# A change to a kernel

A Trainium2 kernel in Tile. Each change is traced through the code before it is run; then its result is given, and at the end why.

## The inputs

From the reference program:

~~~python
D_MODEL = 1024
BATCH = 1
SEQ = 1024
DEPTH = 1
CHUNK = 64
N_MIXERS = 3
PLE_DIM = 256
EPS = 1e-6
MLA_HEADS = 16
MLA_Q_LORA = 384
MLA_KV_LORA = 256
MLA_NOPE = 64
MLA_ROPE = 32
MLA_V = 64
MLA_WIDTH = MLA_HEADS * MLA_V
MLA_IN = MLA_Q_LORA + MLA_KV_LORA + MLA_ROPE + MLA_WIDTH
ROPE_THETA = 10000.0
Q_BLOCK = 128
CONV_WIDTH = 3
CONV_DIM = D_MODEL
CONV_IN = 4 * CONV_DIM
MLSTM_HEADS = 4
MLSTM_INNER = 2 * D_MODEL
MLSTM_DV = MLSTM_INNER // MLSTM_HEADS
MLSTM_DK = MLSTM_DV // 2
MLSTM_IN = 2 * MLSTM_HEADS * MLSTM_DK + 3 * MLSTM_INNER + 2 * MLSTM_HEADS
A_DK = 128
A_DV = 128
A_HEADS = D_MODEL // (2 * A_DV)
CONV_K = 4
B_DK = 128
B_DV = 128
B_HEADS = D_MODEL // (2 * B_DV)
ROPE_BASE = 10000.0
N_GROUPS = 8
EXPERTS_PER_GROUP = 8
N_EXPERTS = N_GROUPS * EXPERTS_PER_GROUP
TOP_K = 2
D_EXPERT = 256
A_QK = A_HEADS * A_DK
A_V = A_HEADS * A_DV
A_CONV = 2 * A_QK + A_V
B_QK = B_HEADS * B_DK
B_V = B_HEADS * B_DV
D_MIX = A_V + B_V
D_IN = sum(IN_SIZES)
def setup_inputs(seed=0):
    out = dict(first_inputs(seed))
    for name, value in second_inputs(seed + 1).items():
        if name != "x":
            out[name + "_2"] = value
    return out
def setup_inputs(seed=0):
    import zlib
    import numpy as np
    out = dict(_drawn_inputs(seed))
    spreads = {}
    factors = {'norm_g': 6.865,
     'mla_q_norm': 8.0,
     'mla_kv_norm': 8.0,
     'norm_a_2': 3.854,
     'norm_b_2': 4.569,
     'ffn_norm_2': 2.705,
     'final_norm_2': 2.879}
    for name, (base, spread) in spreads.items():
        noise = np.random.default_rng([zlib.crc32(name.encode()), seed]).standard_normal(out[name].shape)
        drawn = base * np.exp(spread * noise) if base else spread * noise
        out[name] = jnp.asarray(drawn.astype(out[name].dtype))
    for name, factor in factors.items():
        out[name] = (out[name] * factor).astype(out[name].dtype)
    return out
~~~

## The kernel

This version passes the check below. Parts that the changes do not touch are left out, as marked.

~~~python
import math
from contextlib import ExitStack
import numpy as np
import concourse.bass as bass
import concourse.tile as tile
from concourse import mybir
from concourse._compat import with_exitstack
F32 = mybir.dt.float32
F32R = mybir.dt.float32r
I32 = mybir.dt.int32
F16 = mybir.dt.float16
AF = mybir.ActivationFunctionType
OP = mybir.AluOpType
AX = mybir.AxisListType
T = 1024
D = 1024
NB = 8
# ... lines 18 to 21 left out
V_NG, V_QN, V_KVN, V_FN, V_AN, V_FFN, V_CONV, V_INVF, V_SGN = 0, 8, 11, 13, 21, 29, 37, 85, 86
# ... lines 23 to 28 left out
    rest, parts = 2.0 * math.pi, []
    for _ in range(n):
# ... lines 31 to 36 left out
def merge(*threads):
    live = [[0.0, i, g, w] for i, (g, w) in enumerate(threads)]
    while live:
        t = min(live, key=lambda x: (x[0], x[1]))
        try:
            t[0] += next(t[2]) / t[3]
        except StopIteration:
            live.remove(t)
def both(*threads):
    live = [[0.0, i, t[0], t[1]] for i, t in enumerate(threads) if t]
    while live:
        t = min(live, key=lambda x: (x[0], x[1]))
        try:
            n = next(t[2])
            t[0] += n / t[3]
            yield n
        except StopIteration:
            live.remove(t)
def part(g, cost):
    while cost > 0:
        n = next(g)
        cost -= n
        yield n
def lag(g, cost):
    yield cost
    yield from g
class Prog:
# ... lines 64 to 66 left out
        self.wp = ctx.enter_context(tc.tile_pool(name="w", bufs=2))
        self.ps = ctx.enter_context(tc.tile_pool(name="ps", bufs=1, space=bass.MemoryType.PSUM))
        self.n, self.nbufs = 0, {}
    def name(self, s):
        self.n += 1
        return f"{s}_{self.n}"
    def blk(self, tag, bufs, dt=F32, shape=(128, 1024), pool=None):
        pool = pool or self.bp
        bufs = self.nbufs.setdefault((id(pool), tag), bufs)
        return pool.tile(list(shape), dt, tag=tag, bufs=bufs, name=self.name(tag))
    def mm(self, shape=(128, 1024)):
        return self.ps.tile(list(shape), F32, tag="mm", bufs=2, name=self.name("mm"))
    def st(self, shape=(128, 512)):
        return self.ps.tile(list(shape), F32, tag="st", bufs=3, name=self.name("st"))
    def op_(self, shape=(128, 512)):
        return self.ps.tile(list(shape), F32, tag="o", bufs=1, name=self.name("o"))
    def split(self, src, hi, lo, gain=None):
        nc = self.nc
        if gain is None:
            nc.scalar.activation(hi, src, AF.Copy)
            nc.vector.tensor_tensor(lo, src, hi.bitcast(F32), op=OP.subtract)
        else:
            nc.scalar.activation(hi, src, AF.Copy, scale=gain)
# ... lines 90 to 101 stand in the diff
        t.matmul(out, l[0], r[0], start=start, stop=False)
        t.matmul(out, l[0], r[1], start=False, stop=False)
        t.matmul(out, l[1], r[0], start=False, stop=stop)
    def dense_t(self, w, act, ps=None):
        kt = len(act)
        ps = ps if ps is not None else self.mm()
        for k in range(kt):
            for h in range(2):
                s = slice(h * 512, h * 512 + 512)
                self.mm3(ps[:, s], [x[:, k * 128:(k + 1) * 128] for x in w],
                         [x[:, s] for x in act[k]], k == 0, k == kt - 1)
        return ps
# ... lines 114 to 118 left out
    def sum_cols(self, acc):
        nc, x = self.nc, acc[0]
        n = x.shape[1] // 128
        ps = self.st((128, 8))
        for b in range(n):
            nc.tensor.matmul(ps[:, b:b + 1], x[:, b * 128:(b + 1) * 128], self.ones[:, :1], start=True, stop=True)
        cols = self.small((128, n))
        nc.vector.tensor_copy(cols, ps[:, :n])
        return cols
    def small(self, shape, dt=F32, bufs=6):
        return self.cp.tile(list(shape), dt, tag=f"sm{shape[1:]}", bufs=bufs, name=self.name("sm"))
# ... lines 130 to 139 left out
    def rstd(self, ssq, d):
        v = self.small((128, ssq.shape[1]))
        self.nc.vector.tensor_scalar(v, ssq, 1.0 / d, EPS, op0=OP.mult, op1=OP.add)
        return self.rsqrt(v)
    def row(self, col, out=None):
        nc, n = self.nc, col.shape[1]
        r = out if out is not None else (self.blk("row", 2) if n == 8 else self.h5("row1", 2))
        for h in range(0, n, 4):
            ps = self.st((128, 4, 128))
            for b in range(4):
                nc.tensor.transpose(ps[:, b], col[:, h + b:h + b + 1].to_broadcast([128, 128]), self.ident)
            nc.scalar.activation(r[:, h * 128:(h + 4) * 128].rearrange("p (b t) -> p b t", b=4), ps, AF.Copy)
        return r
# ... lines 153 to 156 left out
        self.ident = self.cst[:, C_ID * 128:C_ID * 128 + 128]
# ... lines 158 to 167 left out
    def col(self, v, k=0):
        return self.vec[:, v + k:v + k + 1]
# ... lines 170 to 175 left out
        sn, cs = (self.blk("tab", 2, pool=self.o1) for _ in range(2))
        nc.vector.tensor_copy(ang, pi)
        nc.vector.tensor_scalar(ang, ang, self.col(V_INVF), None, op0=OP.mult)
# ... lines 179 to 186 left out
        nc.scalar.activation(cs, k, AF.Sin, bias=self.halfpi, scale=-1.0)
        nc.scalar.activation(sn, ang, AF.Sin)
        nc.vector.tensor_scalar(sn, sn, self.col(V_SGN), None, op0=OP.mult)
        self.cosT, self.sinT = cs, sn
    def qk0(self, dt=F32):
        return self.blk("qk0", 8, dt, pool=self.o1)
    def phase1(self):
# ... lines 194 to 201 stand in the diff
            hi, lo = self.blk("x", 16, F32R), self.blk("x", 16, F32R)
            self.split(raw, hi, lo, self.col(V_NG, k))
            x.append((hi, lo))
# ... lines 205 to 220 stand in the diff
                nc.vector.tensor_tensor(t1[64:96], ps[64:96], self.cosT[64:96], op=OP.mult)
                nc.vector.tensor_tensor(t2[64:96], ps[96:128], self.sinT[96:128], op=OP.mult)
                nc.vector.tensor_tensor(t1[64:96], t1[64:96], t2[64:96], op=OP.add)
# ... lines 224 to 261 stand in the diff
                    h, l = ((self.qk0(F32R) if b == 0 else self.blk("qk1", 8, F32R)) for _ in range(2))
                    lst[b][0].append(h)
# ... lines 264 to 266 left out
            for hh in range(2):
                self.split(self.krope[64:96], K[b][0][hh][64:96], K[b][1][hh][64:96])
# ... lines 269 to 289 stand in the diff
            wv = W.pop(("v", g))
            v0, v1 = (self.blk("v", 4, shape=(128, 4, 256)) for _ in range(2))
            V[g] = [x[:, i] for x in (v0, v1) for i in range(4)]
            for tb in range(0, 8, 2):
                ps = self.st((128, 2, 256))
                for u in range(2):
                    ts = slice((tb + u) * 128, (tb + u) * 128 + 128)
                    for k in range(2):
                        self.mm3(ps[:, u], [x[:, ts] for x in self.ckv[k]],
                                 [x[:, k * 256:(k + 1) * 256] for x in wv], k == 0, k == 1)
                nc.scalar.activation((v0, v1)[tb // 4][:, tb % 4:tb % 4 + 2], ps, AF.Copy)
                yield 1300
        W = {}
        def loads(p):
            if p < 8:
                W["q", p] = self.wload(a["wq"][p], 384)
                W["k", p] = self.wload(a["wk"][p], 256)
# ... lines 307 to 349 left out
        def before(p):
            yield from prep(p)
            yield from maxima(p)
        def main(p):
# ... lines 354 to 393 left out
            def finish(hf, acc):
                rs = self.st()
# ... lines 396 to 405 stand in the diff
            for n, u in enumerate(units):
# ... lines 407 to 419 left out
        def main2(p):
# ... lines 421 to 423 left out
            yield from last()
            yield from m
# ... lines 426 to 450 stand in the diff
            merge(*th)
        merge((last(), 1))
    def dump(self, name, ap, shape=None):
        if self.dbg:
            d = self.nc.dram_tensor("dbg_" + name, list(shape or ap.shape), F32, kind="ExternalOutput").ap()
            self.nc.sync.dma_start(d, ap)
    def half(self, tag="t", bufs=1, dt=F32, shape=(128, 4, 128)):
        bufs = self.nbufs.setdefault((id(self.bp), tag), bufs)
        return self.bp.tile(list(shape), dt, tag=tag, bufs=bufs, name=self.name(tag))
    def dram(self, shape, name):
        return self.dp.tile(list(shape), F32, name=name)
# ... lines 462 to 468 stand in the diff
    def dense_h(self, w, act):
        ps = self.st()
# ... lines 471 to 473 left out
    def h5(self, tag, bufs=2):
        return self.half(tag, bufs, shape=(128, 512))
# ... lines 476 to 506 stand in the diff
        for m in range(8):
            gs = self.dense_p(self.wload(a["wg"][m], 1024), x1)
            wp = self.wload(a["wp"][m], 256)
            if m == 0:
# ... lines 511 to 517 stand in the diff
                us = self.st()
# ... lines 519 to 533 left out
            nc.vector.tensor_scalar(u, u, self.col(V_FN, m), None, op0=OP.mult)
            nc.sync.dma_start(self.x2_d[m], u)
# ... lines 536 to 542 stand in the diff
        v = self.small((128, 8))
        b = self.sum_cols(sb)
        nc.vector.tensor_tensor(v, r2, r2, op=OP.mult)
# ... lines 546 to 558 stand in the diff
    def conv_mm(self, m):
        nc, a = self.nc, self.a
        w = self.wload(a["w2"][m], 1024)
        ps = self.cps[m] = self.mm()
        for k in range(8):
            for h in range(2):
                x = self.h[h][k]
                self.mm3(ps[:, h * 512:h * 512 + 512], [y[:, k * 128:(k + 1) * 128] for y in w],
                         [x[:, 0], x[:, 1]], k == 0, k == 7)
            yield 1300
    def conv_tile(self, m, cols):
        nc, a = self.nc, self.a
        if m not in self.cps:
            yield from self.conv_mm(m)
# ... lines 573 to 587 stand in the diff
        y, th = self.blk("y", 2, pool=self.px), self.blk("th", 1, pool=self.px)
# ... lines 589 to 592 left out
        nc.scalar.activation(th, y, AF.Tanh, scale=0.5)
        nc.vector.scalar_tensor_tensor(y, th, 1.0, y, op0=OP.add, op1=OP.mult)
# ... lines 595 to 610 left out
        self.later = later
    def u_(self, tag, bufs, pool, dt=F32, shape=(128, 4, 128)):
        bufs = self.nbufs.setdefault((id(pool), tag), bufs)
        return pool.tile(list(shape), dt, tag=tag, bufs=bufs, name=self.name(tag))
# ... lines 615 to 623 stand in the diff
        dt = self.rep[:, None, R_DT:R_DT + 4].to_broadcast([128, 8, 4])
# ... lines 625 to 628 left out
        nc.scalar.activation(t, t, AF.Exp, scale=-1.0)
# ... lines 630 to 641 left out
        self.dump("gc", self.gc)
# ... lines 643 to 667 stand in the diff
        return col[:, :, None].to_broadcast([128, 4, 128])
# ... lines 669 to 679 left out
    def delta_a(self, c):
        nc, p = self.nc, self.px
        V, A, G, PE = nc.vector, nc.scalar, nc.gpsimd, nc.tensor
# ... lines 683 to 713 left out
        yield 930
# ... lines 715 to 721 stand in the diff
        G.tensor_tensor(f1[:, 0], kT, er, op=OP.mult)
        G.tensor_tensor(f1[:, 1], qT, er, op=OP.mult)
# ... lines 724 to 728 left out
    def invert32(self):
# ... lines 730 to 748 left out
    def delta_b(self, c):
# ... lines 750 to 756 stand in the diff
        nc.sync.dma_start(f[2][:, 1], self.tok_d[2][c])
# ... lines 758 to 763 left out
        ms = []
# ... lines 765 to 788 left out
    def delta_c(self, c):
        nc, p = self.nc, self.py
        V, A, G, PE = nc.vector, nc.scalar, nc.gpsimd, nc.tensor
# ... lines 792 to 841 left out
    def retention(self, c):
        nc = self.nc
        V, A, G, PE = nc.vector, nc.scalar, nc.gpsimd, nc.tensor
# ... lines 845 to 847 left out
        res = []
# ... lines 849 to 863 left out
        _, qf, kk, kf = res
# ... lines 865 to 892 left out
    def gated(self, i, c):
# ... lines 894 to 899 left out
        ps = self.st((128, 4, 128))
        for h in range(4):
            nc.tensor.transpose(ps[:, h], g[:, h], self.ident)
        hf, t = c // 4, (c % 4) * 128
# ... lines 904 to 910 stand in the diff
        yield 650
    def proj_out(self, hf):
# ... lines 913 to 932 left out
    def block2(self):
        nc, tc, a = self.nc, self.tc, self.a
        self.mx, self.x3, self.ch = {}, [], {}
# ... lines 936 to 941 left out
        def chain(*g):
            for x in g:
                yield from x
        self.rn = [self.keep((128, 8, 4), f"rn{i}") for i in range(2)]
        with tc.tile_pool(name="px", bufs=1) as self.px:
            z = self.blk("invx", 1, pool=self.px)
            nc.gpsimd.memset(z, 0.0)
# ... lines 949 to 970 stand in the diff
            merge((part(sw, 42000), 42000), (part(ret, 20000), 20000))
            merge((part(sw, 31000), 31000), (both((ret, 22000), (chain(*[self.gated(0, c) for c in range(8)]), 5200)), 28000))
            merge((sw, 10500), (chain(*[self.gated(1, c) for c in range(4)]), 8000))
            self.r2row = self.row(self.r2, self.rcrow)
            merge((self.proj_out(0), 41000), (chain(*[self.gated(1, c) for c in range(4, 8)]), 8000))
    def router_half(self, h):
        nc = self.nc
        V, A, G, PE = nc.vector, nc.scalar, nc.gpsimd, nc.tensor
# ... lines 979 to 994 left out
    def router(self):
        nc, a = self.nc, self.a
        V, A, G, PE = nc.vector, nc.scalar, nc.gpsimd, nc.tensor
# ... lines 998 to 1033 left out
        gm, og = first_max(gl)
# ... lines 1035 to 1046 left out
        m1, o1 = first_max(e8)
        e9 = k8("e9")
        V.scalar_tensor_tensor(e9, o1, -BIG, e8, op0=OP.mult, op1=OP.add)
        m2, o2 = first_max(e9)
# ... lines 1051 to 1055 left out
        self.w1, self.w2 = self.keep((128, 8), "w1"), self.keep((128, 8), "w2")
        V.tensor_tensor(self.w1, s, gw, op=OP.mult)
        V.tensor_tensor(self.w2, self.w1, d, op=OP.mult)
# ... lines 1059 to 1082 left out
        mx, rn = k1(), self.half("t32", 1, shape=(128, 32))
# ... lines 1084 to 1093 left out
    def tables(self):
        nc = self.nc
        V, PE = nc.vector, nc.tensor
        tb = self.st((128, 32))
# ... lines 1098 to 1107 left out
        V.tensor_scalar(t, tb, 0.0, 4096.0, op0=OP.is_equal, op1=OP.mult)
        V.tensor_tensor(t, t, tb, op=OP.add)
        V.tensor_scalar(t, t, -1.0, None, op0=OP.add)
        V.tensor_copy(self.sidx, t)
# ... lines 1112 to 1121 stand in the diff
        V, A, G, PE = nc.vector, nc.scalar, nc.gpsimd, nc.tensor
# ... lines 1123 to 1126 left out
        ps = self.mm((128, 8, 128))
# ... lines 1128 to 1144 left out
        A.activation(hT, hp, AF.Copy, scale=0.5)
# ... lines 1146 to 1156 left out
    def moe(self):
# ... lines 1158 to 1163 left out
        with self.tc.For_i(0, rounds, 1):
            for r in self.ranks:
                nc.vector.tensor_scalar(r, r, -float(CAP), None, op0=OP.add)
            self.tables()
# ... lines 1168 to 1182 stand in the diff
            V.scalar_tensor_tensor(x, y[0], self.w1[:, c:c + 1], x, op0=OP.mult, op1=OP.add)
            V.scalar_tensor_tensor(x, y[1], self.w2[:, c:c + 1], x, op0=OP.mult, op1=OP.add)
# ... lines 1185 to 1189 left out
    def run(self, stop=99):
# ... lines 1191 to 1193 left out
        self.og_d = self.dram((8, 128, T), "og_d")
        self.x2_d = self.dram((8, 128, T), "x2_d")
        self.u2_d = [[self.dram((2, 128, 512), f"u2_{i}_{j}") for j in range(4)] for i in range(5)]
# ... lines 1197 to 1199 left out
        self.h2_d = self.dram((T, D), "h2_d")
# ... lines 1201 to 1216 stand in the diff
            with tc.tile_pool(name="p2c", bufs=1) as self.bp:
                self.wr = self.blk("wrt", 1, shape=(128, 8, 72))
# ... lines 1219 to 1222 left out
                if stop > 4:
                    with tc.tile_pool(name="p2r", bufs=1) as self.py:
                        self.lt = self.blk("lt", 1, pool=self.py)
                        self.router()
                if stop > 5:
# ... lines 1228 to 1233 stand in the diff
    r["xT"] = np.ascontiguousarray(f("x")[0].T).reshape(8, 128, T)
    r["positions"] = np.ascontiguousarray(f("positions"))
    def tiles(w, cols):
        k = w.shape[0] // 128
        return np.ascontiguousarray(w[:, cols].reshape(k, 128, len(cols)).transpose(1, 0, 2).reshape(128, -1))
    ar = np.arange
    w1 = f("mla_w_in")[0]
    kr = ar(640, 672)
    sw = np.concatenate([kr[16:], kr[:16]])
    mt = [ar(i * 128, i * 128 + 128) for i in range(5)] + [np.concatenate([kr, kr, kr, sw])] + \
         [ar(672 + i * 128, 800 + i * 128) for i in range(8)]
    r["w1"] = np.stack([tiles(w1, c) for c in mt])
    wq, wkv = f("mla_w_q_b")[0], f("mla_w_kv_b")[0]
# ... lines 1247 to 1254 stand in the diff
                    (V_AN, "attn_norm_2", 8), (V_FFN, "ffn_norm_2", 8)):
        vec[:, v:v + k] = f(n).reshape(k, 128).T
# ... lines 1257 to 1270 left out
    aux = np.zeros((2, 17, T), np.float32)
    aux[0, :16] = ch[None] == c16
    aux[1, :16] = np.where(ch[None] > c16, -BIG, 0.0)
    aux[1, 16] = 1.0
    r["aux"] = aux
    r["pT"] = np.ascontiguousarray(f("p")[0, 0].T).reshape(2, 128, T)
    ms = [ar(i * 128, i * 128 + 128) for i in range(8)]
# ... lines 1278 to 1288 stand in the diff
    dn = f("w_down_2")[0].reshape(NE, 2, 128, 1024)
    r["wexp"] = np.concatenate([gu.reshape(NE, 4, 128, 1024), dn], 1)
# ... lines 1291 to 1295 left out
    pp = np.arange(1.0, 129.0)[:, None]
# ... lines 1297 to 1318 left out
    ins = {k[3:-5]: nc.dram_tensor(k, v.shape, mybir.dt.from_np(v.dtype), kind="ExternalInput").ap()
           for k, v in arrays.items()}
# ... lines 1321 to 1325 left out
~~~

## The check

Each version is built for the chip and then run in the instruction-level simulator with its race detector on. The run must end, and the outputs must be finite and agree with the reference within bounds. A version can fail by a data race, a semaphore race, a deadlock, NaN or inf, wrong values, a read of memory that it has not written, or a refusal by the build. The simulator fills memory that was never written with NaN and refuses most reads of bytes that still belong to an earlier tile. Tile gives a tile its slot at its first write; tiles of one tag take their slots in the order in which the code first writes them, while other ready work may be reordered; a deadlock over slots is found when the kernel is built.

## Change 1, to the kernel above

~~~diff
--- before.py
+++ after.py
@@ -90,12 +90,16 @@
             nc.vector.scalar_tensor_tensor(lo, src, gain, hi.bitcast(F32), op0=OP.mult, op1=OP.subtract)
     def wload(self, ap, w, eng=None):
         nc = self.nc
-        raw = self.wp.tile([128, 1024], F32, tag="wraw", name=self.name("wraw"))
-        hi = self.wp.tile([128, 1024], F32R, tag="whi", name=self.name("whi"))
-        lo = self.wp.tile([128, 1024], F32R, tag="wlo", name=self.name("wlo"))
+        raw = self.wp.tile([128, 1056], F32, tag="wraw", name=self.name("wraw"))
+        hi = self.wp.tile([128, 1056], F32R, tag="whi", name=self.name("whi"))
+        lo = self.wp.tile([128, 1056], F32R, tag="wlo", name=self.name("wlo"))
         nc.sync.dma_start(raw[:, :w], ap)
-        nc.scalar.activation(hi[:, :w], raw[:, :w], AF.Copy)
-        (eng or nc.gpsimd).tensor_tensor(lo[:, :w], raw[:, :w], hi[:, :w].bitcast(F32), op=OP.subtract)
+        cuts = [0, w // 2, w] if w > 512 else [0, w]
+        for i in range(len(cuts) - 1):
+            r = slice(cuts[i], cuts[i + 1])
+            nc.scalar.activation(hi[:, r], raw[:, r], AF.Copy)
+            (nc.vector if i == 0 else eng or nc.gpsimd).tensor_tensor(lo[:, r], raw[:, r], hi[:, r].bitcast(F32),
+                                                                      op=OP.subtract)
         return hi, lo
     def mm3(self, out, l, r, start, stop):
         t = self.nc.tensor
@@ -194,8 +198,9 @@
         nc, a = self.nc, self.a
         self.halfpi = self.cp.tile([128, 1], F32, name="halfpi")
         nc.vector.memset(self.halfpi, math.pi / 2)
-        w0 = self.wload(a["w1"][0], 1024)
-        x, sq = [], []
+        x, sq = self.x, []
+        ws = [self.wload(a["w1"][m], 1024) for m in range(2)]
+        pss = [[x[:, 0:512], x[:, 512:1024]] for x in (self.mm(), self.mm())]
         for k in range(NB):
             raw = self.blk("xraw", 2)
             nc.sync.dma_start(raw, a["xT"][k])
@@ -205,16 +210,15 @@
             s = self.blk("sq", 2)
             nc.scalar.activation(s, raw, AF.Square)
             self.add_sq(sq, s)
+            for ps, w in zip(pss, ws):
+                self.dense_k(ps, w, x, k)
         cs = []
-        for m in range(6):
-            w = w0 if m == 0 else self.wload(a["w1"][m], 1024)
-            ps = self.dense_t(w, x)
-            if m == 0:
-                row0 = self.row(self.rstd(self.sum_cols(sq), D))
-                self.rope_tables()
+        def evac(m, ps):
             if m < 5:
                 c = self.qk0()
-                nc.vector.tensor_tensor(c, ps, row0, op=OP.mult)
+                for h in range(2):
+                    s = slice(h * 512, h * 512 + 512)
+                    nc.vector.tensor_tensor(c[:, s], ps[h], row0[:, s], op=OP.mult)
                 cs.append(c)
             else:
                 t1, t2 = self.qk0(), self.qk0()
@@ -224,38 +228,70 @@
                 nc.vector.tensor_tensor(t1[64:96], t1[64:96], row0[64:96], op=OP.mult)
                 self.krope = self.blk("kr", 1, pool=self.o1)
                 nc.vector.tensor_copy(self.krope[64:96], t1[64:96])
+        cols = self.sum_cols(sq)
+        w2, ps2 = self.wload(a["w1"][2], 1024), [self.st(), self.st()]
+        for k in range(NB):
+            self.dense_k(ps2, w2, x, k)
+        row0 = self.row(self.rstd(cols, D), self.blk("row", 1))
+        for m in range(3):
+            evac(m, (*pss, ps2)[m])
+        self.rope_tables()
         self.cq, self.ckv = [], []
-        for lst, lo_, hi_, gv, res in ((cs, 0, 3, V_QN, self.cq), (cs, 3, 5, V_KVN, self.ckv)):
+        def cnorm(lo_, hi_, gv, res):
             sqs = []
             for k in range(lo_, hi_):
                 s = self.blk("sq", 2)
-                nc.scalar.activation(s, lst[k], AF.Square)
+                nc.scalar.activation(s, cs[k], AF.Square)
                 self.add_sq(sqs, s)
-            row = self.row(self.rstd(self.sum_cols(sqs), (hi_ - lo_) * 128))
+            yield 0
+            row = self.row(self.rstd(self.sum_cols(sqs), (hi_ - lo_) * 128), self.blk("xraw", 2))
             for k in range(lo_, hi_):
-                nc.vector.scalar_tensor_tensor(lst[k], lst[k], self.col(gv, k - lo_), row,
+                nc.vector.scalar_tensor_tensor(cs[k], cs[k], self.col(gv, k - lo_), row,
                                                op0=OP.mult, op1=OP.mult)
                 h, l = (self.blk("c", 10, F32R, pool=self.o1) for _ in range(2))
-                self.split(lst[k], h, l)
+                self.split(cs[k], h, l)
                 res.append((h, l))
-        for m in range(8):
-            ps = self.dense_t(self.wload(a["w1"][6 + m], 1024), x)
-            t, th = self.blk("xraw", 2), self.blk("z", 1)
-            nc.vector.tensor_tensor(t, ps, row0, op=OP.mult)
+            yield 0
+        nq, nkv = cnorm(0, 3, V_QN, self.cq), cnorm(3, 5, V_KVN, self.ckv)
+        next(nq)
+        for m in range(3, 6):
+            w, ps = self.wload(a["w1"][m], 1024), self.mm()
+            for k in range(NB):
+                self.dense_k(ps, w, x, k)
+            evac(m, [ps[:, 0:512], ps[:, 512:1024]] if m < 5 else ps)
+            if m == 3:
+                next(nq)
+            elif m == 4:
+                next(nkv)
+        self.nkv = nkv
+        self.row0 = row0
+    def dense_k(self, ps, w, act, k):
+        for h in range(2):
+            s = slice(h * 512, h * 512 + 512)
+            self.mm3(ps[h] if isinstance(ps, list) else ps[:, s], [x[:, k * 128:(k + 1) * 128] for x in w],
+                     [x[:, s] for x in act[k]], k == 0, k == NB - 1)
+    def z_tiles(self, ms):
+        nc, a = self.nc, self.a
+        for m in ms:
+            w, ps = self.wload(a["w1"][6 + m], 1024), self.mm()
+            for k in range(NB):
+                self.dense_k(ps, w, self.x, k)
+                yield 1300
+            t, th = self.blk("xraw", 2), self.blk("sq", 2)
+            nc.vector.tensor_tensor(t, ps, self.row0, op=OP.mult)
             nc.scalar.activation(th, t, AF.Tanh, scale=0.5)
             nc.vector.scalar_tensor_tensor(t, th, 1.0, t, op0=OP.add, op1=OP.mult)
             nc.sync.dma_start(self.zs_d[m], t)
             self.dump(f"z{m}", t)
-        for k in range(3):
-            self.dump(f"cqh{k}", self.cq[k][0].bitcast(F32))
-            self.dump(f"cql{k}", self.cq[k][1].bitcast(F32))
     def attention(self):
-        nc, a = self.nc, self.a
+        nc, a, tc = self.nc, self.a, self.tc
         Q, K = [], []
-        aux = [self.blk("rq", 2) for _ in range(2)]
-        for i in range(2):
-            nc.sync.dma_start(aux[i][96:113], a["aux"][i])
-        for b in range(2):
+        tmp = lambda: self.blk("sq", 2) if self.bp is p1 else self.blk("rq", 2)
+        p1 = self.bp
+        def operands(b):
+            aux = [tmp() for _ in range(2)]
+            for i in range(2):
+                nc.sync.dma_start(aux[i][96:113], a["aux"][i])
             for lst, i in ((Q, 0), (K, 1)):
                 lst.append(([], []))
                 for hh in range(2):
@@ -269,21 +305,23 @@
         V, RQ = {}, {}
         def rope_q(g):
             w = W.pop(("r", g))
-            wx = [[x[:, (k * 256 + i * 128):(k * 256 + i * 128) + 128] for x in w] for k in range(3)
-                  for i in range(2)]
-            t = []
-            for i in range(2):
-                ps = self.mm()
-                for k in range(3):
-                    for h in range(2):
-                        s = slice(h * 512, h * 512 + 512)
-                        self.mm3(ps[:, s], wx[k * 2 + i], [x[:, s] for x in self.cq[k]], k == 0, k == 2)
-                        yield 650
-                r = self.blk("rq", 2)
-                nc.vector.tensor_tensor(r, ps, (self.cosT, self.sinT)[i], op=OP.mult)
-                t.append(r)
+            wx = [[x[:, k * 128:k * 128 + 128] for x in w] for k in range(3)]
+            ps = self.mm()
+            for k in range(3):
+                for h in range(2):
+                    s = slice(h * 512, h * 512 + 512)
+                    self.mm3(ps[:, s], wx[k], [x[:, s] for x in self.cq[k]], k == 0, k == 2)
+                    yield 650
+            t = [tmp(), tmp()]
+            nc.scalar.activation(t[0], ps, AF.Copy)
+            for h in range(4):
+                for i in range(2):
+                    r0, r1 = 32 * h + 16 * i, 32 * h + 16 * (1 - i)
+                    nc.sync.dma_start(t[1][r0:r0 + 16], t[0][r1:r1 + 16])
+            nc.vector.tensor_tensor(t[0], t[0], self.cosT, op=OP.mult)
+            nc.vector.tensor_tensor(t[1], t[1], self.sinT, op=OP.mult)
             nc.gpsimd.tensor_tensor(t[0], t[0], t[1], op=OP.add)
-            rh, rl = (self.blk("RQ", 2, F32R) for _ in range(2))
+            rh, rl = (self.blk("RQ", 2, F32R, pool=self.o1) for _ in range(2))
             self.split(t[0], rh, rl)
             RQ[g] = (rh, rl)
         def values(g):
@@ -396,10 +434,13 @@
                 for hh in range(2):
                     nc.tensor.matmul(rs[64 * hh:64 * hh + 64], self.twos, acc[:, hh], start=True, stop=True)
                 yield 910
-                rc = self.h5("rc", 1)
+                rc = zs[hf]
                 nc.vector.reciprocal(rc, rs)
                 nc.vector.tensor_tensor(og[hf], og[hf], rc, op=OP.mult)
-                nc.sync.dma_start(self.og_d[p][:, hf * 512:hf * 512 + 512], og[hf])
+                if p < 7:
+                    nc.sync.dma_start(self.og_d[p][:, hf * 512:hf * 512 + 512], og[hf])
+                else:
+                    self.og.setdefault(7, []).append(self.pair((self.A, self.B)[hf](), og[hf]))
                 self.dump(f"og{p}_{hf}", og[hf])
             yield from score(*units[0])
             late = None
@@ -426,25 +467,37 @@
         self.pending = None
         self.twos = self.cp.tile([128, 64], F32, name="twos")
         nc.vector.memset(self.twos, 2.0)
-        W["r", 0], W["v", 0] = self.wload(a["wr"][0], 768), self.wload(a["wv"][0], 512)
-        merge((rope_q(0), 1))
-        loads(0)
-        merge((before(0), 1))
-        merge((values(0), 1))
         def chain(*g):
             for x in g:
                 yield from x
+        def prologue():
+            next(self.nkv)
+            yield 0
+            operands(0)
+            W["r", 0] = self.wload(a["wr"][0], 384)
+            yield from rope_q(0)
+            loads(0)
+            yield from before(0)
+        merge((self.z_tiles(range(1)), 1))
+        merge((self.z_tiles(range(1, 8)), 73000), (prologue(), 30000))
+        self.cut()
+        operands(1)
+        W["v", 0] = self.wload(a["wv"][0], 512)
+        merge((values(0), 1))
         for p in range(8):
             th = [(main2(p), 27000)]
             g = p // 2 + 1
             if p % 2 and g < 4:
-                W["r", g] = self.wload(a["wr"][g], 768)
+                W["r", g] = self.wload(a["wr"][g], 384)
             if p < 7:
                 loads(p + 1)
                 if p % 2 and g < 4:
                     th.append((chain(rope_q(g), before(p + 1)), 30000))
                 else:
                     th.append((before(p + 1), 21000))
+            else:
+                self.cut2()
+                th.append((self.ple_start(), 20000))
             if p % 2 == 0 and g < 4:
                 W["v", g] = self.wload(a["wv"][g], 512)
                 th.append((values(g), 6500))
@@ -462,7 +515,9 @@
     def A(self, dt=F32R, shape=(128, 2, 512)):
         return self.blk("A", 8, dt, shape, pool=self.o2)
     def B(self, dt=F32R, shape=(128, 2, 512)):
-        return self.blk("B", 16, dt, shape, pool=self.o2)
+        return self.blk("B", 8, dt, shape, pool=self.o2)
+    def E(self, dt=F32R, shape=(128, 2, 512)):
+        return self.blk("E", 8, dt, shape, pool=self.o3)
     def pair(self, t, src, gain=None):
         self.split(src, t[:, 0], t[:, 1], gain)
         return t
@@ -476,31 +531,26 @@
     def ple(self):
         nc, a, bp = self.nc, self.a, self.bp
         U = lambda t, b: self.u_(t, b, bp, shape=(128, 512))
-        self.h = ([], [])
-        self.rc, self.r2 = (self.o2.tile([128, 8], F32, name=n) for n in ("rc", "r2"))
-        self.rcrow = self.blk("rcrow", 1, pool=self.o2)
         hv = lambda h: slice(h * 512, h * 512 + 512)
         C = lambda: self.blk("C", 8, F32R, (128, 2, 512))
-        og, x1, pp = [], [], []
-        for k in range(8):
-            t = self.blk("ld", 2)
-            nc.sync.dma_start(t, self.og_d[k])
-            og.append([self.pair((self.A, self.B)[h](), t[:, hv(h)]) for h in range(2)])
-        sq = []
+        og, x1, pp, sq = self.og, [], [], []
         for m in range(8):
-            w = self.wload(a["wo"][m], 1024)
             xr = self.blk("u", 2)
             nc.sync.dma_start(xr, a["xT"][m])
-            ps = self.dense_p(w, og)
+            if m < 2:
+                w, ps = self.first[m]
+                self.dense_pk(ps, w, og, 7, 8)
+            else:
+                ps = self.dense_p(self.wload(a["wo"][m], 1024), og)
             nc.vector.tensor_tensor(xr, ps, xr, op=OP.add)
-            x1.append([self.pair((self.B, C)[h](), xr[:, hv(h)]) for h in range(2)])
-            s = self.blk("ld", 2) if m else self.blk("sb", 1)
+            x1.append([self.pair((self.E, C)[h](), xr[:, hv(h)]) for h in range(2)])
+            s = self.ld() if m else self.blk("sb", 1)
             nc.scalar.activation(s, xr, AF.Square)
             self.add_sq(sq, s)
             for h in range(2):
                 self.dump(f"x1_{m}_{h}", xr[:, hv(h)])
         for k in range(2):
-            t = self.blk("ld", 2)
+            t = self.ld()
             nc.sync.dma_start(t, a["pT"][k])
             pp.append([self.pair(self.blk("p", 4, F32R, (128, 2, 512)), t[:, hv(h)]) for h in range(2)])
         sa, sb = [], []
@@ -511,7 +561,7 @@
                 row1 = self.row(self.rstd(self.sum_cols(sq), D), self.rcrow)
                 fn2 = self.small((128, 8))
                 nc.vector.tensor_tensor(fn2, self.vec[:, V_FN:V_FN + 8], self.vec[:, V_FN:V_FN + 8], op=OP.mult)
-            t, u = self.blk("ld", 2), self.blk("u", 2)
+            t, u = self.ld(), self.blk("u", 2)
             nc.vector.tensor_tensor(t, gs, row1, op=OP.mult)
             nc.scalar.activation(t, t, AF.Tanh, scale=0.5)
             for h in range(2):
@@ -536,7 +586,6 @@
             for h in range(2):
                 self.h[h].append(self.pair((self.A, self.B)[h](), u[:, hv(h)], self.col(V_AN, m)))
         self.cps, self.later = {}, None
-        merge((self.conv_mm(12), 1))
         merge((self.conv_mm(4), 1))
         r2 = self.rstd(self.sum_cols(sa), D)
         nc.vector.tensor_copy(self.r2, r2)
@@ -546,13 +595,33 @@
         nc.vector.tensor_tensor(v, v, b, op=OP.mult)
         rb = self.rstd(v, D)
         nc.vector.tensor_tensor(self.rc, r2, rb, op=OP.mult)
+        merge((self.conv_mm(5), 1))
         self.row(self.rc, self.rcrow)
+    def ld(self):
+        return self.blk("ld", 2, pool=self.p2l)
+    def og_pair(self, k):
+        t = self.ld()
+        self.nc.sync.dma_start(t, self.og_d[k])
+        self.og[k] = [self.pair((self.A, self.B)[h](), t[:, h * 512:h * 512 + 512]) for h in range(2)]
+    def ple_start(self):
+        self.h, self.og = ([], []), {}
+        self.rc, self.r2 = (self.o2.tile([128, 8], F32, name=n) for n in ("rc", "r2"))
+        self.rcrow = self.blk("rcrow", 1, pool=self.o2)
+        self.first = [(self.wload(self.a["wo"][m], 1024), self.mm()) for m in range(2)]
+        for k in range(7):
+            self.og_pair(k)
+            yield 0
+            for w, ps in self.first:
+                self.dense_pk(ps, w, self.og, k, 8)
+                yield 1300
+    def dense_pk(self, ps, w, act, k, n):
+        for h in range(2):
+            self.mm3(ps[:, h * 512:h * 512 + 512], [y[:, k * 128:(k + 1) * 128] for y in w],
+                     [act[k][h][:, 0], act[k][h][:, 1]], k == 0, k == n - 1)
     def dense_p(self, w, act):
         ps = self.mm()
-        for k, x in enumerate(act):
-            for h in range(2):
-                self.mm3(ps[:, h * 512:h * 512 + 512], [y[:, k * 128:(k + 1) * 128] for y in w],
-                         [x[h][:, 0], x[h][:, 1]], k == 0, k == len(act) - 1)
+        for k in range(len(act)):
+            self.dense_pk(ps, w, act, k, len(act))
         return ps
     def keep(self, shape, name, dt=F32):
         return self.bp.tile(list(shape), dt, name="k_" + name)
@@ -573,15 +642,6 @@
         ps = self.cps.pop(m)
         if self.later:
             yield from self.later()
-        if m == 12:
-            u = self.u_("cvx", 2, self.px, shape=(128, 1032))
-            nc.vector.tensor_tensor(u[:, 8:1032], ps, self.rcrow, op=OP.mult)
-            def later():
-                self.ab = u
-                self.gates()
-                yield 1000
-            self.later = later
-            return
         u = self.u_("cvx", 2, self.px, shape=(128, 1032))
         nc.vector.memset(u[:, 0:8], 0.0)
         nc.vector.tensor_tensor(u[:, 8:1032], ps, self.rcrow, op=OP.mult)
@@ -615,9 +675,7 @@
     def gates(self):
         nc = self.nc
         k = lambda n: self.keep((128, 8, 4), n)
-        ps = self.mm((128, 8, 128))
-        for c in range(NB):
-            nc.tensor.transpose(ps[:, c], self.ab[:, 8 + c * 128:8 + (c + 1) * 128], self.ident)
+        ps = self.ab
         self.beta, g, t, x = k("beta"), k("g"), k("gt"), k("gx")
         nc.scalar.activation(t, ps[:, :, 0:4], AF.Tanh, scale=0.5)
         nc.vector.tensor_scalar(self.beta, t, 0.5, 0.5, op0=OP.mult, op1=OP.add)
@@ -643,25 +701,57 @@
         self.dump("beta", self.beta)
     def sweep(self, i):
         nc, a = self.nc, self.a
-        w = [self.wload(a["w3"][i, u], 1024, nc.vector) for u in range(2)]
-        for tb in range(0, NB, 2):
-            ps = self.mm((128, 2, 512))
-            s = self.u_("usw", 2, self.bp, shape=(128, 2, 256))
-            for v in range(2):
-                ts = slice(((tb + v) % 4) * 128, ((tb + v) % 4) * 128 + 128)
-                for k in range(8):
-                    x = self.h[tb // 4][k]
-                    self.mm3(ps[:, v, 0:256], [x[:, 0, ts], x[:, 1, ts]],
-                             [y[:, (k % 4) * 256:(k % 4) * 256 + 256] for y in w[k // 4]], k == 0, k == 7)
-                    if k % 2:
-                        yield 654
-                nc.scalar.activation(s[:, v], ps[:, v, 0:256], AF.Copy, scale=self.rc[:, tb + v:tb + v + 1])
-            if i >= 6:
-                th = self.u_("gth", 1, self.py, shape=(128, 2, 256))
-                nc.scalar.activation(th, s, AF.Tanh, scale=0.5)
-                nc.vector.scalar_tensor_tensor(s, th, 1.0, s, op0=OP.add, op1=OP.mult)
-            nc.sync.dma_start(self.u2_d[i // 2][tb // 2][:, :, (i % 2) * 256:(i % 2) * 256 + 256]
-                              .rearrange("b p c -> p b c"), s)
+        if i == 0:
+            self.ab = self.keep((128, 8, 8), "ab")
+            w = [self.wload(a["w30"][u], 1056, nc.vector) for u in range(2)]
+            for tb in range(0, NB, 2):
+                ps = self.mm((128, 2, 512))
+                for v in range(2):
+                    for u in range(2):
+                        self.sweep_k(ps[:, v, 0:264], w[u], tb + v, u, 264)
+                        yield 1340
+                    nc.scalar.activation(self.ab[:, tb + v], ps[:, v, 256:264], AF.Copy,
+                                         scale=self.rc[:, tb + v:tb + v + 1])
+                self.sweep_out(i, tb, ps[:, :, 0:256])
+            return
+        pss = [self.mm((128, 4, 256)) for _ in range(2)]
+        for u in range(2):
+            w = self.wload(a["w3"][i - 1, u], 1024)
+            for tb in range(NB):
+                self.sweep_k(pss[tb // 4][:, tb % 4], w, tb, u, 256)
+                if u and tb % 2:
+                    self.sweep_out(i, tb - 1, pss[tb // 4][:, tb % 4 - 1:tb % 4 + 1])
+                yield 1308
+    def sweep_k(self, ps, w, tb, u, n):
+        ts = slice((tb % 4) * 128, (tb % 4) * 128 + 128)
+        t = self.nc.tensor
+        shared = n == 256
+        def go():
+            first = None
+            for k in range(4):
+                x = self.h[tb // 4][4 * u + k]
+                for i, (p, q) in enumerate(((0, 0), (0, 1), (1, 0))):
+                    m = t.matmul(ps, x[:, p, ts], w[q][:, k * n:k * n + n],
+                                 start=u == k == i == 0 and not (shared and tb % 2),
+                                 stop=u == 1 and k == 3 and i == 2 and not (shared and tb % 2 == 0))
+                    first = first or m
+            return first
+        if shared and u == 0 and tb % 2:
+            with self.tc.issue_after(self.clears.ins):
+                go()
+        else:
+            self.clears = go()
+    def sweep_out(self, i, tb, ps):
+        nc = self.nc
+        s = self.u_("usw", 2, self.bp, shape=(128, 2, 256))
+        for v in range(2):
+            nc.scalar.activation(s[:, v], ps[:, v], AF.Copy, scale=self.rc[:, tb + v:tb + v + 1])
+        if i >= 6:
+            th = self.u_("gth", 1, self.py, shape=(128, 2, 256))
+            nc.scalar.activation(th, s, AF.Tanh, scale=0.5)
+            nc.vector.scalar_tensor_tensor(s, th, 1.0, s, op0=OP.add, op1=OP.mult)
+        nc.sync.dma_start(self.u2_d[i // 2][tb // 2][:, :, (i % 2) * 256:(i % 2) * 256 + 256]
+                          .rearrange("b p c -> p b c"), s)
     def u2(self, i, c):
         return self.u2_d[i][c // 2][c % 2].rearrange("p (h d) -> p h d", h=4)
     def bc(self, col):
@@ -715,7 +805,7 @@
         ap = self.st((128, 4, 128))
         for h in range(4):
             PE.matmul(ap[:, h], kT[:, h], qT[:, h], start=True, stop=True)
-        f0, f1 = (self.B(F32, (128, 2, 4, 128)) for _ in range(2))
+        f0, f1 = (self.E(F32, (128, 2, 4, 128)) for _ in range(2))
         V.tensor_tensor(f0[:, 0], ap, dt, op=OP.mult)
         G.tensor_tensor(f0[:, 1], tok[0], self.bc(self.kdec[:, c]), op=OP.mult)
         nc.sync.dma_start(self.sp_d[c][0], f0)
@@ -750,7 +840,7 @@
         nc, p = self.nc, self.py
         V, A, G, PE = nc.vector, nc.scalar, nc.gpsimd, nc.tensor
         U = lambda t, b: self.u_(t, b, p)
-        f = [self.B(F32, (128, 2, 4, 128)) for _ in range(4)]
+        f = [self.E(F32, (128, 2, 4, 128)) for _ in range(4)]
         nc.sync.dma_start(f[2][:, 0], self.nn_d[c].rearrange("h p i -> p h i"))
         for i in range(2):
             nc.sync.dma_start(f[3][:, i], self.xx_d[i, c].rearrange("h p i -> p h i"))
@@ -904,7 +994,7 @@
         for kp in range(2):
             key = (hf, 2 * i + kp)
             if key not in self.mx:
-                self.mx[key] = [(self.B, self.A)[i]() for _ in range(2)]
+                self.mx[key] = [(self.E, self.A)[i]() for _ in range(2)]
             mh, ml = (x[:, :, t:t + 128] for x in self.mx[key])
             nc.scalar.activation(mh, ps[:, 2 * kp:2 * kp + 2], AF.Copy)
             nc.vector.tensor_tensor(ml, ps[:, 2 * kp:2 * kp + 2], mh.bitcast(F32), op=OP.subtract)
@@ -949,22 +1039,25 @@
             for u in range(2):
                 for i in range(4):
                     nc.sync.dma_start(self.xx_d[u, 2 * i:2 * i + 2].rearrange("c h (p j) i -> (c h p) (j i)", p=16), z)
-            merge((chain(*[self.conv_tile(m, self.rn[m // 4] if m < 8 else None)
-                           for m in (12, 4, 5, 6, 7, 0, 1, 2, 3, 8)]), 1))
-            def values():
-                for m in range(9, 12):
-                    yield from self.conv_tile(m, None)
+            def conv(*ms):
+                return chain(*[self.conv_tile(m, self.rn[m // 4] if m < 8 else None) for m in ms])
+            def rest():
                 yield from self.later()
-            merge((chain(values(), part(w0 := self.sweep(0), 10500)), 3 * 11700 + 11800),
-                  (chain(*[self.delta_a(c) for c in range(8)]), 8 * 3800))
-            merge((w0, 10500), (self.invert32(), 6200))
-            merge((self.sweep(1), 1))
+            merge((conv(4, 5), 1))
+            merge((self.sweep(0), 1))
+            self.gates()
+            merge((conv(6, 7, 0, 1, 2, 3, 8), 1))
+            sw = self.sweep(1)
+            merge((chain(conv(9, 10, 11), rest(), part(sw, 10500)), 3 * 11700 + 11800),
+                  (lag(chain(*[self.delta_a(c) for c in range(8)]), 6000), 8 * 3800))
+            merge((sw, 10500), (self.invert32(), 6200))
+            merge((self.sweep(2), 1))
         with tc.tile_pool(name="py", bufs=1) as self.py:
             def rule():
                 yield from self.delta_b(0)
                 for c in range(8):
                     yield from both((self.delta_b(c + 1), 6600) if c < 7 else None, (self.delta_c(c), 4650))
-            merge((chain(*[self.sweep(i) for i in range(2, 6)]), 84000), (rule(), 90000))
+            merge((chain(*[self.sweep(i) for i in range(3, 6)]), 63000), (rule(), 80000))
         with tc.tile_pool(name="pr", bufs=1) as self.py:
             ret = chain(*[self.retention(c) for c in range(8)])
             sw = chain(*[self.sweep(i) for i in (8, 9, 6, 7)])
@@ -1112,10 +1205,12 @@
         V.tensor_scalar(u, t, 1024.0, -1024.0, op0=OP.is_ge, op1=OP.mult)
         V.tensor_tensor(u, u, t, op=OP.add)
         V.tensor_copy(self.gidx, u)
-    def expert_load(self, e):
-        w = [self.B(F32, (128, 1024)) for _ in range(4)] + [self.A(F32, (128, 1024)) for _ in range(2)]
+    def expert_load(self, p):
+        w = [[], []]
         for i in range(6):
-            self.nc.sync.dma_start(w[i], self.a["wexp"][e, i])
+            for e in range(2):
+                w[e].append((self.E, self.A, self.B)[i // 2](F32, (128, 1024)))
+                self.nc.sync.dma_start(w[e][i], self.a["wexp"][2 * p + e, i])
         return w
     def expert_pair(self, p, w):
         nc = self.nc
@@ -1168,15 +1263,14 @@
             self.experts()
     def experts(self):
         for p in range(NE // 2):
-            w = [self.expert_load(2 * p), self.expert_load(2 * p + 1)]
-            self.expert_pair(p, w)
+            self.expert_pair(p, self.expert_load(p))
     def final(self):
         nc = self.nc
         V, A, G = nc.vector, nc.scalar, nc.gpsimd
         fn2 = self.blk("row", 1)
         nc.sync.dma_start(fn2, self.a["frow"][1])
         for c in range(NB):
-            y = [self.B(F32, (128, 1024)) for _ in range(2)]
+            y = [(self.A, self.B, self.E)[c % 3](F32, (128, 1024)) for _ in range(2)]
             for i in range(2):
                 nc.sync.dma_start(y[i], self.y_d[i * T + c * 128:i * T + (c + 1) * 128, :])
             x = self.xt[c]
@@ -1201,16 +1295,27 @@
         self.y_d = self.dram((2 * T, D), "y_d")
         self.o_d = [[self.dram((128, 4, 128), f"o_{i}_{c}") for c in range(8)] for i in range(2)]
         self.consts()
-        with tc.tile_pool(name="o1", bufs=1) as self.o1:
-            with tc.tile_pool(name="p1", bufs=1) as self.bp:
-                self.phase1()
-            with tc.tile_pool(name="att", bufs=1) as self.bp:
-                if stop > 1:
-                    self.attention()
-        with tc.tile_pool(name="o2", bufs=1) as self.o2:
-            with tc.tile_pool(name="p2a", bufs=1) as self.bp:
-                if stop > 2:
-                    self.ple()
+        st = {}
+        def enter(key, side="left"):
+            st[key] = ExitStack()
+            return st[key].enter_context(tc.tile_pool(name=key, bufs=1, side=side))
+        def cut():
+            st["p1"].close()
+            self.bp = enter("att")
+        def cut2():
+            st["o1"].close()
+            self.o2, self.p2l = enter("o2", "right"), enter("p2l", "right")
+        self.cut, self.cut2 = cut, cut2
+        self.o1, self.bp = enter("o1", "right"), enter("p1")
+        self.x = []
+        self.phase1()
+        self.attention()
+        st["att"].close()
+        self.o3 = enter("o3")
+        with tc.tile_pool(name="p2a", bufs=1) as self.bp:
+            self.ple()
+        st["p2l"].close()
+        if stop > 3:
             with tc.tile_pool(name="p2b", bufs=1) as self.bp:
                 if stop > 3:
                     self.block2()
@@ -1228,6 +1333,8 @@
                     with tc.tile_pool(name="p2m", bufs=1) as self.py:
                         self.moe()
                     self.final()
+        st["o3"].close()
+        st["o2"].close()
 def pack(inp):
     f = lambda n: np.asarray(inp[n])
     r = {}
@@ -1247,8 +1354,7 @@
     r["wq"] = np.stack([tiles(wq, np.concatenate([(2 * p + h) * 96 + ar(64) for h in range(2)])) for p in range(8)])
     r["wk"] = np.stack([tiles(wkv, np.concatenate([(2 * p + h) * 128 + ar(64) for h in range(2)])) for p in range(8)])
     r["wr"] = np.stack([tiles(wq, np.concatenate(
-        [(4 * g + h) * 96 + 64 + ar(32) for h in range(4)] +
-        [(4 * g + h) * 96 + 64 + (ar(32) + 16) % 32 for h in range(4)])) for g in range(4)])
+        [(4 * g + h) * 96 + 64 + ar(32) for h in range(4)])) for g in range(4)])
     r["wv"] = np.stack([tiles(wkv, np.concatenate([(4 * g + h) * 128 + 64 + ar(64) for h in range(4)])) for g in range(4)])
     vec = np.zeros((128, V_N), np.float32)
     for v, n, k in ((V_NG, "norm_g", 8), (V_QN, "mla_q_norm", 3), (V_KVN, "mla_kv_norm", 2), (V_FN, "final_norm", 8),
@@ -1278,11 +1384,11 @@
     for n, k in (("wo", "mla_w_out"), ("wg", "ple_gate"), ("wp", "ple_proj"), ("wo2", "w_out_2")):
         r[n] = np.stack([tiles(f(k)[0], c) for c in ms])
     w2 = f("w_in_2")[0]
-    r["w2"] = np.stack([tiles(w2, ar(i * 128, i * 128 + 128)) for i in range(12)] +
-                       [tiles(w2, np.tile(ar(2048, 2056), 16))])
+    r["w2"] = np.stack([tiles(w2, ar(i * 128, i * 128 + 128)) for i in range(12)])
     cols = np.concatenate([ar(2056, 4104), ar(1536, 2048)])
     r["w3"] = np.stack([tiles(w2, cols[i * 256:i * 256 + 256]).reshape(128, 2, 1024).transpose(1, 0, 2)
-                        for i in range(10)])
+                        for i in range(1, 10)])
+    r["w30"] = tiles(w2, np.concatenate([cols[:256], ar(2048, 2056)])).reshape(128, 2, 1056).transpose(1, 0, 2).copy()
     r["wrt"] = np.ascontiguousarray(np.concatenate([f("w_router_group_2")[0], f("w_router_expert_2")[0]], 1)
                                     .reshape(8, 128, 72).transpose(1, 0, 2))
     gu = np.concatenate([f("w_gate_2")[0], f("w_up_2")[0]], 2).reshape(NE, 4, 2, 128, 512).transpose(0, 1, 3, 2, 4)
~~~

### Trace

1. Hunks in order.
- `wload`: tiles grow to 1056 columns and are split in two cuts on VectorE and GpSimd.
- `phase1`: tiles 0 and 1 accumulate in two `mm` tiles while x arrives, tile 2 in two `st` tiles; `evac`, `cnorm`, `z_tiles`; `z` and one `row` slot go.
- `attention`: `tmp`, `operands(b)`, a 384-column `rope_q` with partition-swap DMAs, `RQ` in `o1`, `prologue`, `cut`, `cut2`, `ple_start`.
- `finish`: `rc = zs[hf]`; the last head pair stays in SBUF.
- Pools: `B` goes from 16 to 8, new `E` (8) in `o3`; `ld` moves to `p2l`.
- `ple`: partial sums from `self.first`.
- `conv_tile` 12 becomes 8 extra columns of `sweep(0)`; `gates` reads `self.ab`.
- `sweep`: `u` outermost, two `mm` tiles, two groups per bank, `issue_after`.
- `delta_a`, `delta_b`, `gated`: `E` for `B`; `expert_load`, `final`: `E` beside `A` and `B`.
- `block2`: the merges through `py` are reordered; the `pr` merges are not.
- `pack`: `wr`, `w2`, `w3`, `w30`.

2. `wload`: for w=1056 the cuts are 0, 528, 1056, for 1024 they are 0, 512, 1024, and for 384 one cut. They cover `[:, :w]` exactly, all in SBUF, so GpSimd is legal. The six tiles add 768 bytes per partition.

3. `phase1` PSUM: could row0 deadlock on `st`? `cols` takes one slot and is copied out; `ps2` holds two. `row` needs two `st` tiles in turn. The first takes the slot freed by `cols`, is evacuated, and its slot goes back to the free pool for the second. `evac(2)` then frees `ps2`. Three slots suffice.

4. `sq` has two slots. `next(nq)` leaves one accumulator, released by the second `next(nq)` after m=3. `next(nkv)` leaves another; `z_tiles(range(1))` uses the other slot for `th`. `prologue` runs `next(self.nkv)` before `operands(0)` asks for two `aux` tiles. Closed by that order.

5. `rope_q`: for h=0, rows 0:16 receive rows 16:32 and rows 16:32 receive 0:16; h=3 does 96:112 and 112:128 likewise. This equals the removed `(ar(32) + 16) % 32` columns. `t[0]` is multiplied only after the DMAs in code order, so the write after read is tracked.

6. `cut2` closes `o1` before `main2(7)` is traced. Does pair 7 read `o1`? Its operands are `qk1` tiles if b is p % 2, and `operands(1)` runs after `cut`, so these lie in `att`. The score lines are left out. `ple_start` holds both `mm` slots; whether `main` asks for `mm` is also left out, while the printed `finish` uses `st`.
`og_pair(6)` comes after six trips of 2600, at 15600/20000 of its thread, whereas `main2(7)` runs `last()`, which writes `og_d[6]`, ahead of the rest of `m`. `self.og` is set at the first step of `ple_start`, long before `finish` of pair 7.

7. `A` and `B`: eight `og` pairs use 8 of each; `self.h` reuses them after m=7 of the output projection. `x1` has 8 `E` and 8 `C`. In `gated`, 2 halves × 2 kp × 2 = 8 `E`. The counts fit.

8. `sweep_k` with n=256: tb=0 and tb=1 share one 2 KiB bank. tb=0, u=0 starts and clears the bank's bits. tb=1 never starts, so its first matmul finds clear bits and overwrites, which is the idiom the Trainium skill's PSUM page allows for disjoint columns. Could the scheduler put tb=1 before the clear? `issue_after(self.clears.ins)` ties it to that first matmul. At u=1 both add. For n=264 each v has its own bank and its own start.

9. `sweep(0)`: 4 × 264 = 1056 matches `w30`; columns 256:264 go to `self.ab[:, tb + v]`, shape 8, scaled by `rc`. `gates()` runs after that merge. `w3[i - 1]` matches `range(1, 10)`.

10. Who writes what `gated` reads under the unchanged `pr` merges? The columns are `ar(2056, 4104)` then `ar(1536, 2048)`, and `i >= 6` gets the gate activation; so sweeps 8 and 9 give `u2_d[4]`, the first mixer's gate, and 6 and 7 give `u2_d[3]`, the second's. The order `(8, 9, 6, 7)` beside `gated(0)` then `gated(1)` fits this. The load line itself is left out.
Formerly a step was 654 with 32 per sweep. `part(sw, 42000)` took 65 steps and the 31000 part 48: 113, or 17 into sweep 7. Its store for tb 2 and 3 had just been traced, enough for `gated(1, 0..3)`.

11. Now a step is 1308 and a sweep has 16. The parts take 33 and 24 steps: 57, or 9 into sweep 7. That is all of u=0 and only tb=0 of u=1; nothing of sweep 7 is stored. In `merge((sw, 10500), (chain(*[self.gated(1, c) ...` sw goes first: tb=1, storing `u2_d[3][0]`, clock 0.125. With the printed `yield 650`, `gated(1, 0)` ends at 0.081 and `gated(1, 1)` at 0.163; both are served. sw does tb=2, clock 0.249, no store. The gated clock 0.163 is lower, so `gated(1, 2)` is traced, then `gated(1, 3)` at 0.244. Both need `u2_d[3][1]`, whose columns 256:512 are stored only at tb=3.

12. Does Tile repair this? It orders accesses in traced order, so the later store waits for the earlier read. The read gets DRAM never written: NaN in half the gate for chunks 2 and 3. More yields in the unseen part of `gated` could delay it, but the 5200 weight for eight chunks equals 8 × 650, one yield each.

13. The shared-bank sums, pools and swaps close on printed lines. The fault met is the gate of chunks 2 and 3 read before sweep 7 stores it. It follows from trace order on every schedule, given the unseen load. Forecast: the run ends with NaN found.

Verdict before the run: it produces NaN or inf (chance of passing: 27 in 100).

### Result

The version produced NaN or inf.

~~~text
NonfiniteError: u2_3_1_82 has 32768 nan elements, 50%
~~~

## Trying a fix

Steps 11 to 13 found this fault. `u2_3_1` is `u2_d[3][1]`; 32768 is 50% of one chunk's 128 × 512 values, likely chunk 2's columns 256:512. A repair must trace sweep 7's tb=3 store before `gated(1, 2)`; the merge holding both is the place.

~~~diff
--- before.py
+++ after.py
@@ -1064,5 +1064,5 @@
             merge((part(sw, 42000), 42000), (part(ret, 20000), 20000))
             merge((part(sw, 31000), 31000), (both((ret, 22000), (chain(*[self.gated(0, c) for c in range(8)]), 5200)), 28000))
-            merge((sw, 10500), (chain(*[self.gated(1, c) for c in range(4)]), 8000))
+            merge((sw, 10500), (lag(chain(*[self.gated(1, c) for c in range(4)]), 3000), 8000))
             self.r2row = self.row(self.r2, self.rcrow)
             merge((self.proj_out(0), 41000), (chain(*[self.gated(1, c) for c in range(4, 8)]), 8000))
~~~

The lag puts the gated clock at 0.375 before any chunk is traced. Sweep 7 reaches 0.374 only after tb=3, so both stores into `u2_d[3]` for chunks 0 to 3 come first, whatever `gated` yields. The last tb=4 to 7 follow before the next merge. No tile or slot count changes. The remaining risk is a second fault behind the NaN, in `proj_out`, the expert loads or `final`. Chance of passing: 85 in 100.

The patched version passed the check.

The pass confirms the cure: the lag of 3000 starts the gated clock at 0.375, after tb=3's store. It was not run on a chip. It gives up some interleaving: chunks 0 and 1, already served, are held back in the trace too. A larger budget in place of `part(sw, 31000)` was another place to mend. Chunk 2 as the reader rests on the left-out load in `gated`; the try says "likely".

## Why change 1 failed

The code's trace order decides the case: Tile makes a later store wait for an earlier traced read, and never moves the store in front of it. A chip would therefore gate with stale DRAM bytes (not run). The old kernel finished and stored each pair of chunks before it began the next, and 17 of 32 steps into sweep 7 was just past the store that chunks 2 and 3 need. With `u` outermost the first eight of the 16 steps store nothing, so 9 of 16 leaves every store of sweep 7 still to come, although nearly the same share of the sweep is traced.

The trace in hindsight. The trace's forecast was right, and steps 11 and 12 decided it. Recounted, 57 − 48 = 9 and the clocks 0.125, 0.163, 0.244 and 0.249 hold; so do the 113 old steps and 17 of step 10. Steps 10 to 12 rested on the left-out load in `gated` and on one yield per chunk, a guess from 5200 = 8 × 650. The failing run supports the load. It also bounds the yields: the read came before `sw`, at clock 0.249, took tb=3, so `gated(1, 0)` and `gated(1, 1)` had together cost less than about 1993 of the 8000. The pass of the patched version supports the order, but not the yield count, since the lag holds back all four chunks whatever `gated` yields. Step 6 left `main2(7)` open, so step 13 said too much in writing that the pools close on printed lines: the operands of pair 7 and its use of `mm` are in left-out lines. The pass shows that nothing there, nor anything after the gate, fails the check.

To carry over. When a generator's step size or the point where it stores changes, recount every `part` and `merge` budget that places its stores before another thread's reads, above all budgets the change leaves alone.
